# A change to a kernel

A Trainium2 kernel in Tile for eight cores. Each change is traced through the code before it is run; then its result is given, and at the end why.

## The inputs

From the reference program:

~~~python
D_MODEL = 1024
BATCH = 1
SEQ = 512
DEPTH = 2
N_MIXERS = 2
N_GLA_LAYERS = (DEPTH + 1) // 2
N_ATTN_LAYERS = DEPTH // 2
GRID_W = 64
GLA_HEADS = 4
GLA_KEY_DIM = D_MODEL // 2
GLA_VAL_DIM = D_MODEL
GLA_DK = GLA_KEY_DIM // GLA_HEADS
GLA_DV = GLA_VAL_DIM // GLA_HEADS
GLA_GATE_RANK = 16
GLA_GATE_NORMALIZER = 16.0
GLA_CHUNK = 64
GLA_IN_DIM = 2 * GLA_KEY_DIM + 2 * GLA_VAL_DIM + 2 * GLA_GATE_RANK
ATTN_HEAD_DIM = 128
ATTN_Q_HEADS = D_MODEL // ATTN_HEAD_DIM
ATTN_KV_HEADS = 2
ATTN_GROUP = ATTN_Q_HEADS // ATTN_KV_HEADS
ATTN_QKV_DIM = (ATTN_Q_HEADS + 2 * ATTN_KV_HEADS) * ATTN_HEAD_DIM
QUERY_BLOCK = 128
ROPE_THETA = 10000.0
ROPE_PAIRS_PER_AXIS = ATTN_HEAD_DIM // 4
D_FF = 2816
CONV_WIDTH = 3
NORM_EPS = 1e-6
kernel_name = 'hybrid_gla_gqa2drope_convffn_encoder'
_drawn_inputs = setup_float32
def setup_float32(seed: int = 0) -> dict:
    key = jax.random.key(0)
    ks = jax.random.split(key, 20)
    nrm = lambda k, shape, s: jax.random.normal(k, shape, jnp.float32) * s
    NG, NA = N_GLA_LAYERS, N_ATTN_LAYERS
    return {
        'x': nrm(ks[0], (BATCH, SEQ, D_MODEL), 1.0),
        'norm_mix': 1.0 + nrm(ks[1], (DEPTH, D_MODEL), 0.01),
        'norm_ffn': 1.0 + nrm(ks[2], (DEPTH, D_MODEL), 0.01),
        'gla_w_in': nrm(ks[3], (NG, D_MODEL, GLA_IN_DIM), D_MODEL ** -0.5),
        'gla_w_gate_up_f': nrm(ks[4], (NG, GLA_GATE_RANK, GLA_KEY_DIM), GLA_GATE_RANK ** -0.5),
        'gla_b_gate_f': nrm(ks[5], (NG, GLA_KEY_DIM), 0.1),
        'gla_w_gate_up_b': nrm(ks[6], (NG, GLA_GATE_RANK, GLA_KEY_DIM), GLA_GATE_RANK ** -0.5),
        'gla_b_gate_b': nrm(ks[7], (NG, GLA_KEY_DIM), 0.1),
        'gla_norm': 1.0 + nrm(ks[8], (NG, GLA_DV), 0.01),
        'gla_w_out': nrm(ks[9], (NG, GLA_VAL_DIM, D_MODEL), GLA_VAL_DIM ** -0.5),
        'attn_w_qkv': nrm(ks[10], (NA, D_MODEL, ATTN_QKV_DIM), D_MODEL ** -0.5),
        'attn_q_norm': 1.0 + nrm(ks[11], (NA, ATTN_HEAD_DIM), 0.01),
        'attn_k_norm': 1.0 + nrm(ks[12], (NA, ATTN_HEAD_DIM), 0.01),
        'attn_w_out': nrm(ks[13], (NA, ATTN_Q_HEADS * ATTN_HEAD_DIM, D_MODEL),
                          (ATTN_Q_HEADS * ATTN_HEAD_DIM) ** -0.5),
        'ffn_w_up': nrm(ks[14], (DEPTH, D_MODEL, 2 * D_FF), D_MODEL ** -0.5),
        'ffn_w_conv': nrm(ks[15], (DEPTH, CONV_WIDTH, 2 * D_FF), CONV_WIDTH ** -0.5),
        'ffn_b_conv': nrm(ks[16], (DEPTH, 2 * D_FF), 0.01),
        'ffn_w_down': nrm(ks[17], (DEPTH, D_FF, D_MODEL), D_FF ** -0.5),
    }
def setup_float32(seed=0):
    import zlib
    import numpy as np
    out = dict(_drawn_inputs(seed))
    spreads = {}
    factors = {'norm_mix': 4.313,
     'norm_ffn': 5.795,
     'gla_b_gate_f': 2.853,
     'gla_b_gate_b': 2.903,
     'gla_norm': 8.0,
     'attn_q_norm': 38.552,
     'attn_k_norm': 45.035,
     'ffn_b_conv': 16.48}
    for name, (base, spread) in spreads.items():
        noise = np.random.default_rng([zlib.crc32(name.encode()), seed]).standard_normal(out[name].shape)
        drawn = base * np.exp(spread * noise) if base else spread * noise
        out[name] = __import__('jax').numpy.asarray(drawn.astype(out[name].dtype))
    for name, factor in factors.items():
        out[name] = (out[name] * factor).astype(out[name].dtype)
    return out
def setup_inputs():
    return {k: jnp.asarray(v).astype(jnp.bfloat16) for k, v in setup_float32(0).items()}
~~~

## The kernel

This version passes the check below. Parts that the changes do not touch are left out, as marked.

~~~python
import numpy as np
import ml_dtypes
import concourse.bass as bass
from concourse import mybir
F32 = mybir.dt.float32
F16 = mybir.dt.float16
BF = mybir.dt.bfloat16
U8 = mybir.dt.uint8
AF = mybir.ActivationFunctionType
ALU = mybir.AluOpType
MESH = ("core_a", "core_b", "hbm")
S, D, NQ = 512, 1024, 4
HT = 256
EPS = 1e-6
ASC = 1.0 / 16.0
def input_shard_spec():
    head = ("core_a", "core_b")
    return {
        "ffn_w_down": (None, MESH, None),
        "gla_w_gate_up_f": (None, None, head),
        "gla_w_gate_up_b": (None, None, head),
        "gla_b_gate_f": (None, head),
        "gla_b_gate_b": (None, head),
        "gla_norm": (None, "hbm"),
    }
def _consts():
    p = np.arange(128)
    rot = np.zeros((128, 128), np.float32)
    for d in range(64):
        rot[d + 64, d] = -1.0
        rot[d, d + 64] = 1.0
    le = (p[:, None] <= p[None, :]).astype(np.float32)
    ge = (p[:, None] >= p[None, :]).astype(np.float32)
    mf = (p <= 63).astype(np.float32)[:, None]
    mb = (p >= 64).astype(np.float32)[:, None]
    tri = np.concatenate([le - mf, ge - mb, mf - le, mb - ge, mf, mb, -mf, -mb], 1).astype(np.float16)
    t = np.arange(S)
    inv = 10000.0 ** (-np.arange(32, dtype=np.float64) / 32)
    ang = np.concatenate([(t // 64)[:, None] * inv, (t % 64)[:, None] * inv], 1).T
    ang = np.concatenate([ang, ang], 0)
    cs = np.concatenate([np.cos(ang), np.sin(ang)], 1).astype(np.float32)
    return tri, rot.astype(np.float16), cs, (1.0 - le).astype(np.uint8)
def kernel(tc, ins, outs):
    nc = tc.nc
    out = outs[0]
    V, A, G, PE, SP = nc.vector, nc.scalar, nc.gpsimd, nc.tensor, nc.sync
    tri_n, rot_n, cs_n, cm_n = _consts()
    tri_d = nc.inline_tensor(tri_n, name="c_tri")
    rot_d = nc.inline_tensor(rot_n, name="c_rot")
    cs_d = nc.inline_tensor(cs_n, name="c_cs")
    cm_d = nc.inline_tensor(cm_n, name="c_cm")
    pid = SP.partition_id()
    GR = [list(range(8))]
    from contextlib import ExitStack
    with ExitStack() as st:
        cp = st.enter_context(tc.sbuf_pool(name="cp", bufs=1))
        ps = st.enter_context(tc.psum_pool(name="ps", bufs=8))
        POOLQ = {}
        def T(shape, dt, name):
            return cp.tile(shape, dt, name=name)
        def Q(shape, dt, name):
            return POOLQ["q"].tile(shape, dt, name=name)
        def W(shape, dt, tag, bufs=2):
            return POOLQ["q"].tile(shape, dt, name=tag, tag=tag, bufs=bufs)
        def P(shape=(128, 512), dt=F32):
            return ps.tile(list(shape), dt, name="pp", tag="pp")
        gst = ExitStack()
        POOLQ["q"] = gst.enter_context(tc.sbuf_pool(name="gp", bufs=1))
        w_in = ins["gla_w_in"][0].rearrange("(c p) n -> p c n", p=128)
        wr = Q([128, 8, 32], BF, "wr")
        stg = T([32, 128], BF, "stg")
        A.dma_start(out=stg[0:16, :], in_=ins["norm_mix"].rearrange("a (c p) -> (a c) p", p=128))
        A.dma_start(out=wr[:], in_=w_in[:, :, 3072:3104])
        A.preload_act_table_set("natural_log_exp_and_others")
        xo = T([64, D], BF, "xo")
        SP.dma_start(out=xo[:], in_=ins["x"][0].rearrange("(h n) d -> h n d", h=2)[:, bass.ds(pid * 32, 32), :])
        zz = T([128, 512], BF, "zz")
        V.memset(zz[:], 0.0)
# ... lines 79 to 81 left out
        V.memset(wup_g[:], 0.0)
        rT = T([33, S], F16, "rT")
        V.memset(rT[32:33, :], 1.0)
        wq = Q([128, 8, 128], BF, "wq")
        wk_ = Q([128, 8, 128], BF, "wk_")
        SP.dma_start(out=wq[:], in_=w_in[:, :, bass.ds(hd * 128, 128)])
        SP.dma_start(out=wk_[:], in_=w_in[:, :, bass.ds(hd * 128 + 512, 128)])
        SP.dma_start(out=wup_g[0:16, 0, :], in_=ins["gla_w_gate_up_f"][0])
        SP.dma_start(out=wup_g[16:32, 1, :], in_=ins["gla_w_gate_up_b"][0])
        SP.dma_start(out=wup_g[32:33, 0, :], in_=ins["gla_b_gate_f"][:, :])
        SP.dma_start(out=wup_g[32:33, 1, :], in_=ins["gla_b_gate_b"][:, :])
        SP.dma_start(out=stg2[0:1, :], in_=ins["gla_norm"][:, :])
        identf = T([128, 128], F32, "identf")
        G.memset(identf[:], 1.0)
        G.affine_select(out=identf[:], in_=identf[:], pattern=[[-1, 128]], compare_op=ALU.is_equal, fill=0.0, base=0, channel_multiplier=1)
        cbf = T([128, 128], BF, "cbf")
        G.tensor_copy(cbf[:], identf[:])
        identh = T([128, 128], F16, "identh")
        onesb = T([128, 128], BF, "onesb")
        G.memset(onesb[:], 1.0)
# ... lines 102 to 105 left out
        G.dma_start(out=stg2[1:2, :], in_=ins["attn_q_norm"][:, :])
        G.dma_start(out=stg2[2:3, :], in_=ins["attn_k_norm"][:, :])
        G.dma_start(out=stg[16:32, :], in_=ins["norm_ffn"].rearrange("a (c p) -> (a c) p", p=128))
        G.tensor_copy(identh[:], identf[:])
        lsc = T([128, 1], F32, "lsc")
        G.memset(lsc[:], -0.5 * float(np.log(128.0)))
        def gate(dst, src):
            G.tensor_copy(dst, src)
        wv = Q([128, 8, 128], BF, "wv")
        wg = Q([128, 8, 128], BF, "wg")
        tri = Q([128, 516], F16, "tri")
        cm = Q([128, 128], U8, "cm")
        wo1 = cp.tile([128, 8, D], BF, name="wo1", tag="wo")
        wu, wd, cvt = [None, None], [None, None], [None, None]
        def load_ffn(i, src_gate=None):
            wu[i] = T([128, 8, 2, 352], BF, f"wu{i}")
            if src_gate is not None:
                gate(wu[i][0:1, 0, 1, 0:1], src_gate)
            src = ins["ffn_w_up"][i].rearrange("(c p) n -> p c n", p=128)
            for q in range(2):
                for a in (1, 0):
                    SP.dma_start(out=wu[i][:, 4 * q:4 * q + 4, a, :], in_=src[:, 4 * q:4 * q + 4, bass.ds(pid * 352 + a * 2816, 352)])
        def load_wd(i, src_gate=None):
            wd[i] = T([128, 3, D], BF, f"wd{i}")
            if src_gate is not None:
                gate(wd[i][0:1, 0, 0:1], src_gate)
            for q in range(2):
                SP.dma_start(out=wd[i][:, q, :], in_=ins["ffn_w_down"][i, 128 * q:128 * q + 128, :])
            SP.dma_start(out=wd[i][0:96, 2, :], in_=ins["ffn_w_down"][i, 256:352, :])
        kvh = pid // 4
        wqkv = T([128, 8, 384], BF, "wqkv")
        wq_src = ins["attn_w_qkv"][0].rearrange("(c p) n -> p c n", p=128)
        rotm = T([128, 128], F16, "rotm")
        ro = T([128, 8, 2, 32], BF, "ro")
        rog = T([128, 8, 2, 32], F32, "rog")
        hq = [T([128, 2, S], F16, f"hq{q}") for q in range(NQ)]
        h3 = [T([128, 2, S], F16, f"h3{q}") for q in range(NQ)]
        hall = [None] + [[T([128, 4, S], F16, f"hall{i}{q}") for q in range(2)] for i in (1, 2)]
        NR = [2, 4]
        rec = [[[T([128, 8, 8 // NR[h], 32], F16, f"rec{i}{h}{q}") for q in range(NR[h])] for h in range(2)] for i in range(2)]
        rat = [T([128, 8, 32], BF, f"rat{h}") for h in range(2)]
        oall_t = T([128, 8, 512], BF, "oall")
        oall = [[oall_t[64 * h + 32 * q:64 * h + 32 * q + 32] for q in range(2)] for h in range(2)]
        vec = T([128, 40], F32, "vec")
        nm = lambda i: vec[:, 8 * i:8 * i + 8]
        nf = lambda i: vec[:, 16 + 8 * i:24 + 8 * i]
        cv = [T([128, 6, 4], F32, f"cv{i}") for i in range(2)]
        for i in range(2):
            G.memset(cv[i][:], 0.0)
        cc = st.enter_context(tc.collective(
            replica_groups=GR, sems=44,
            shared_outs=[rT[0:32, :]] + oall[0] + oall[1] + [t[:] for l in [[ro, rog], h3, hq, rat] + hall[1:] + rec[0] + rec[1] for t in l]))
        sems = list(cc.sems)
        def bcast(dst, src, kind, pat):
            s = sems.pop(0)
            inc = cc.remote_dma_broadcast_einops(dst, src, remote_sem=s, **{kind: pat})
            cc.wait_inc(s, inc, acquire=[dst])
        def a2a(dst, src):
            bcast(dst, src, "rearrange", "R p S f -> S p R f")
        def gather(dst, src):
            bcast(dst, src, "repeat", "R p f -> S p R f")
        def gather_h(dst, src):
            bcast(dst.rearrange("p c (r t) -> p c r t", t=32), src, "repeat", "R p c t -> S p c R t")
        def gather_q(dst, src):
            bcast(dst[:].rearrange("p c (h r t) -> p c h r t", h=2, t=32), src.rearrange("p c (h t) -> p c h t", h=2), "repeat", "R p c h t -> S p c h R t")
        ENG = mybir.EngineType
        st.enter_context(tc.manual_schedule(engines={ENG.PE, ENG.Pool, ENG.SP}))
        def warm(n, src=None):
            p = P()
            for k in range(n):
                PE.matmul(p[:], lhsT=onesb[:], rhs=zz[:] if src is None else src, start=(k == 0), stop=(k == n - 1))
        f2 = lambda t: t[:].rearrange("p a b -> p (a b)")
        warm(9)
        ssa = Q([64, 4], F32, "ssa")
        j1 = Q([64, 512], BF, "ja")
        j2 = Q([64, 512], BF, "jb")
        A.activation(j1[:], xo[:, 0:512], AF.Square, accum_out=ssa[:, 0:1])
        V.scalar_tensor_tensor(out=j2[:], in0=xo[:, 512:1024], scalar=1.0, in1=xo[:, 512:1024], op0=ALU.mult, op1=ALU.mult, accum_out=ssa[:, 1:2])
        V.tensor_add(ssa[:, 2:3], ssa[:, 0:1], ssa[:, 1:2])
        A.activation(ssa[:, 3:4], ssa[:, 2:3], AF.Ln, bias=epsT[0:64, :], scale=1.0 / D)
        A.activation(ssa[:, 3:4], ssa[:, 3:4], AF.Exp, scale=-0.5)
        dg = Q([64, 64], F16, "dg")
        V.tensor_scalar(dg[:], cbf[0:64, 0:64], ssa[:, 3:4], None, op0=ALU.mult)
        pv = P()
        PE.matmul(pv[:, 0:16], lhsT=stg[0:16, :], rhs=cbf[0:16, 0:16], start=True, stop=True)
        V.tensor_copy(vec[:, 0:16], pv[:, 0:16])
        ph = P((128, 8, 64))
        for c in range(8):
            PE.matmul(ph[:, c, :], lhsT=xo[:, c * 128:(c + 1) * 128], rhs=dg[:], start=True, stop=True)
        hs0 = Q([128, 8, 64], F16, "hs0")
        for q in range(NQ):
            V.tensor_tensor(hs0[:, 2 * q:2 * q + 2, :], ph[:, 2 * q:2 * q + 2, :], vec[:, 2 * q:2 * q + 2].unsqueeze(2).to_broadcast([128, 2, 64]), op=ALU.mult)
        prr = P()
        for c in range(8):
            PE.matmul(prr[0:32, 0:64], lhsT=wr[:, c, :], rhs=hs0[:, c, :], start=(c == 0), stop=(c == 7))
        rs = Q([32, 64], F16, "rs")
        V.tensor_copy(rs[:], prr[0:32, 0:64])
        for q in range(NQ):
            if q == NQ - 1:
                bcast(rT[0:32, :].rearrange("p (h r t) -> p h r t", h=2, t=32), rs[:].rearrange("p (h t) -> p h t", h=2), "repeat", "R p h t -> S p h R t")
            gather_q(h3[q], hs0[:, 2 * q:2 * q + 2, :])
        warm(2, f2(hs0))
        h0 = [h3[c // 2][:, c % 2, :] for c in range(8)]
        g3 = h3[NQ - 2][0:1, 0, 0:1]
        gate(wv[0:1, 0, 0:1], g3)
        SP.dma_start(out=wv[:], in_=w_in[:, :, bass.ds(pid * 128 + 1024, 128)])
        SP.dma_start(out=tri[:], in_=tri_d[:])
        SP.dma_start(out=wg[:], in_=w_in[:, :, bass.ds(pid * 128 + 2048, 128)])
        SP.dma_start(out=cm[:], in_=cm_d[:])
# ... lines 215 to 222 left out
        def conv_mm(i):
            p = P()
            for m in range(6):
                a, k = divmod(m, 3)
                w = 128 if k < 2 else 96
                PE.matmul(p[0:w, m * 4:m * 4 + 4], lhsT=cvt[i][:, a, k * 128:k * 128 + w], rhs=cbf[0:4, 0:4], start=True, stop=True)
            return p
        def conv_evac(i, p):
            for m in range(6):
                w = 128 if m % 3 < 2 else 96
                V.tensor_scalar(cv[i][0:w, m, :], p[0:w, m * 4:m * 4 + 4], ASC if m < 3 else 1.0, None, op0=ALU.mult)
# ... lines 234 to 236 left out
        def pj(p, w, q, m=128):
            for c in (2 * q, 2 * q + 1):
                PE.matmul(p[0:m, :], lhsT=w[:, c, :], rhs=h0[c], start=(c == 0), stop=(c == 7))
# ... lines 240 to 254 left out
        V.scalar_tensor_tensor(out=zas[0][:], in0=zm(0), scalar=-2.0, in1=pzs[0][:], op0=ALU.mult, op1=ALU.add)
# ... lines 256 to 271 left out
        def vmm0(i):
            for c in range(8):
                PE.matmul(pvn[:, i, :], lhsT=h0[c][:, i * 128:(i + 1) * 128], rhs=wv[:, c, :], start=(c == 0), stop=(c == 7))
# ... lines 275 to 293 left out
        A.activation(f2(ki[0]), f2(pb[0]), AF.Exp, scale=1.0 / 16)
        A.activation(f2(ki[1]), f2(pb[1]), AF.Exp, scale=1.0 / 16)
        A.activation(f2(ep[0]), f2(pb[0]), AF.Exp, scale=-1.0 / 16)
        A.activation(f2(ep[1]), f2(pb[1]), AF.Exp, scale=-1.0 / 16)
# ... lines 298 to 316 left out
        CH = [[0, 1, 2], [3, 2, 1]]
        def ktr(d):
            pt = P((128, 4, 128))
            for n in CH[d]:
                PE.transpose(pt[:, n, :], ki[d][:, n, :], identf[:])
            A.copy(kin[d][:, d:d + 3, :], pt[:, d:d + 3, :])
        def scores(d):
            p = P((128, 4, 128))
            for n in range(4):
                PE.matmul(p[:, n, :], lhsT=ki[d][:, n, :], rhs=qd[d][:, n, :], start=True, stop=True)
            pa.append(p)
        def kvs(d):
            p = P((128, 4, 128))
            for n in CH[d]:
                PE.matmul(p[:, n, :], lhsT=kin[d][:, n, :], rhs=vb[:, n, :], start=True, stop=True)
            pkv.append(p)
        pa, pkv = [], []
        def state(d, k):
            n = CH[d][k]
            nx = n + 1 if d == 0 else n - 1
            if k == 0:
                V.tensor_tensor(Sp[d][:, 1 - d:4 - d, :], pkv[d][:, d:d + 3, :], Rx[:, d, d:d + 3].unsqueeze(2).to_broadcast([128, 3, 128]), op=ALU.mult)
            else:
                V.scalar_tensor_tensor(out=Sp[d][:, nx, :], in0=Sp[d][:, n, :], scalar=Rx[:, d, n:n + 1], in1=Sp[d][:, nx, :], op0=ALU.mult, op1=ALU.add)
# ... lines 341 to 362 left out
        V.scalar_tensor_tensor(out=f2(gg), in0=pg[:], scalar=vec[:, 32:33], in1=f2(gs), op0=ALU.mult, op1=ALU.mult)
# ... lines 364 to 366 left out
        for ns in ((0, 1), (2, 3)):
            po = P((128, 2, 128))
            terms = [(0, n) for n in ns if n > 0] + [(1, n) for n in reversed(ns) if n < 3]
            for d, n in terms:
                PE.matmul(po[:, n - ns[0], :], lhsT=Sp[d][:, n, :], rhs=qd[d][:, n, :], start=((d, n) == terms[0]), stop=False)
            pos.append((ns, po))
        for ns, po in pos:
            b = ns[0]
            for n in ns:
                PE.matmul(po[:, n - b, :], lhsT=vn[:, n, :], rhs=att[:, n, :], start=False, stop=(n == ns[1]))
            sl = slice(b * 128, b * 128 + 256)
            h = b // 2
            st_ = lambda ap: ap.rearrange("p (s t) -> p s t", t=32)
            A.activation(so[:, :, h, :], st_(f2(po)), AF.Square)
            V.tensor_mul(sog[:, :, h, :], st_(f2(po)), st_(f2(gg)[:, sl]))
        for d_, s_ in ((ro, so), (rog, sog)):
            a2a(d_[:].rearrange("p r h t -> p r (h t)"), s_[:].rearrange("p r h t -> p r (h t)"))
        cvp = conv_mm(0)
        conv_evac(0, cvp)
        conv_evac(1, conv_mm(1))
        gla.close()
        load_wd(0, rog[0:1, 0, 0, 0:1])
        warm(4)
        gst.close()
        POOLQ["q"] = st.enter_context(tc.sbuf_pool(name="lp", bufs=1, reuse_waits="tile"))
        def rstd_from(psum_ap, n, shape, name):
            r = W(shape, F32, name)
            A.activation(r[:], psum_ap, AF.Ln, bias=epsT[:], scale=1.0 / n)
            A.activation(r[:], r[:], AF.Exp, scale=-0.5)
            return r
        def resid(xo_):
            ps_ = []
            for q in range(2):
                p = P((128, 4, 32))
                PE.matmul(p[:], lhsT=identf[:], rhs=xo_[q], start=True, stop=False)
                ps_.append(p)
            return ps_
        def out_proj(wo, on, ps_, name, norm, mid=None):
            xs = []
            for q in range(2):
                p = ps_[q]
                if q == 1 and mid is not None:
                    mid()
                for j in range(4):
                    jj = q * 4 + j
                    for r in range(8):
                        PE.matmul(p[:, j, :], lhsT=wo[:, r, jj * 128:(jj + 1) * 128], rhs=on[:, r, :], start=False, stop=(j == 3 and r == 7))
                sq = W([128, 4, 32], BF, f"sq{q}")
                A.activation(sq[:], p[:], AF.Square)
                x = T([128, 4, 32], F32, f"{name}{q}")
                V.tensor_copy(x[:], p[:])
                xs.append(x[:])
                norm.feed(x, sq)
            return xs
        f3 = lambda ap: ap.rearrange("p a b -> p (a b)")
        class Norm:
            def __init__(self, wv_, dst, h):
                self.wv, self.dst, self.h = wv_, dst, h
                self.p = P()
                self.sq, self.xw = [], []
            def feed(self, x, sq=None):
                q = len(self.sq)
                if sq is None:
                    sq = W([128, 4, 32], BF, f"sq{q}")
                    A.activation(sq[:], x[:], AF.Square)
                xw = W([128, 4, 32], F32, f"xw{q}")
                G.tensor_tensor(xw[:], x[:], self.wv[:, 4 * q:4 * q + 4].unsqueeze(2).to_broadcast([128, 4, 32]), op=ALU.mult)
                self.sq.append(sq)
                self.xw.append(xw)
            def finish(self, fill=0):
                self.compute(fill)
                self.send()
            def compute(self, fill=0, newton=False):
                for q in range(2):
                    for c in range(4):
                        PE.matmul(self.p[:, 0:32], lhsT=onesb[:], rhs=self.sq[q][:, c, :], start=(q == 0 and c == 0), stop=(q == 1 and c == 3))
                if fill:
                    warm(fill)
                if newton:
                    xv = W([128, 32], F32, "nx")
                    V.tensor_scalar(xv[:], self.p[:, 0:32], 1.0 / D, EPS, op0=ALU.mult, op1=ALU.add)
                    yi = W([128, 32], mybir.dt.int32, "ny")
                    V.tensor_scalar(yi[:], xv[:].bitcast(mybir.dt.int32), 1, None, op0=ALU.logical_shift_right)
                    V.tensor_scalar(yi[:], yi[:], -1, 0x5F3759DF, op0=ALU.mult, op1=ALU.add)
                    r = yi[:].bitcast(F32)
                    for k in range(2):
                        na = W([128, 32], F32, "na")
                        G.tensor_tensor(na[:], r, r, op=ALU.mult)
                        G.tensor_tensor(na[:], na[:], xv[:], op=ALU.mult)
                        G.tensor_scalar(na[:], na[:], -0.5, 1.5, op0=ALU.mult, op1=ALU.add)
                        nb = W([128, 32], F32, "nb")
                        G.tensor_tensor(nb[:], na[:], r, op=ALU.mult)
                        r = nb[:]
                else:
                    r = rstd_from(self.p[:, 0:32], D, [128, 32], "rn")[:]
                self.r = r
            def send(self):
                hs = W([128, 8, 32], F16, "hs")
                for q in range(2):
                    V.tensor_tensor(hs[:, 4 * q:4 * q + 4, :], self.xw[q][:], self.r.unsqueeze(1).to_broadcast([128, 4, 32]), op=ALU.mult)
                    gather_h(self.dst[q][:, :, self.h * HT:(self.h + 1) * HT], hs[:, 4 * q:4 * q + 4, :])
        sqv = ro[:].rearrange("p (h two) a t -> p h two (a t)", two=2)
        p = P((128, 4, 64))
        for k in range(2):
            PE.matmul(p[:], lhsT=onesb[:], rhs=sqv[:, :, k, :], start=(k == 0), stop=(k == 1))
        res = []
        for q in range(NQ):
            px = P((128, 2, 64))
            for j in range(2):
                PE.matmul(px[:, j, :], lhsT=xo[:, (2 * q + j) * 128:(2 * q + j + 1) * 128], rhs=cbf[0:64, 0:64], start=(j == 0), stop=False)
            res.append(px)
        warm(2)
        r = rstd_from(p[:], 256, [128, 4, 64], "rg")
        on = W([128, 8, 64], F16, "on", bufs=1)
        onv = on[:].rearrange("p (h two) t -> p h two t", two=2)
        rgv = rog[:].rearrange("p (h two) a t -> p h two (a t)", two=2)
        for k in range(2):
            V.tensor_tensor(onv[:, :, k, :], rgv[:, :, k, :], r[:], op=ALU.mult)
        x1f = T([128, 8, 64], F32, "x1f")
        x1 = [[x1f[:, 4 * q:4 * q + 4, 32 * h:32 * h + 32] for q in range(2)] for h in range(2)]
        x2, x3 = [None, None], [None, None]
        pn = P()
        sqs, xws = [], []
        def ssq_q(q):
            for c in range(2):
                PE.matmul(pn[:, 0:64], lhsT=onesb[:], rhs=sqs[q][:, c, :], start=(q == 0 and c == 0), stop=(q == NQ - 1 and c == 1))
        for q in range(NQ):
            p = res[q]
            for j in range(2):
                jj = q * 2 + j
                for r_ in range(8):
                    PE.matmul(p[:, j, :], lhsT=wo1[:, r_, jj * 128:(jj + 1) * 128], rhs=on[:, r_, :], start=False, stop=(j == 1 and r_ == 7))
            sq = W([128, 2, 64], BF, f"sq1{q}", bufs=1)
            A.activation(sq[:], p[:], AF.Square)
            V.tensor_copy(x1f[:, 2 * q:2 * q + 2, :], p[:])
            xw = W([128, 2, 64], F32, f"xw1{q}", bufs=1)
            G.tensor_tensor(xw[:], x1f[:, 2 * q:2 * q + 2, :], nf(0)[:, 2 * q:2 * q + 2].unsqueeze(2).to_broadcast([128, 2, 64]), op=ALU.mult)
            sqs.append(sq)
            xws.append(xw)
            if q > 1:
                ssq_q(q - 2)
        ssq_q(2)
        ssq_q(3)
        warm(6)
        r = rstd_from(pn[:, 0:64], D, [128, 64], "rn1")
        hs = W([128, 8, 64], F16, "hs1", bufs=1)
        for q in range(NQ):
            V.tensor_tensor(hs[:, 2 * q:2 * q + 2, :], xws[q][:], r[:].unsqueeze(1).to_broadcast([128, 2, 64]), op=ALU.mult)
            gather_q(hq[q], hs[:, 2 * q:2 * q + 2, :])
        warm(2, f2(hs))
        cst = Q([128, 2 * S], F32, "cst")
        cosT = cst[:, 0:S]
        sinT = cst[:, S:2 * S]
        wo2l = []
        wo2 = cp.tile([128, 8, D], BF, name="wo2", tag="wo")
        wo2l.append(wo2)
        g0 = hq[3][0:1, 0, S - 1:S]
        gate(wqkv[0:1, 0, 128:129], g0)
        SP.dma_start(out=wqkv[:, :, 128:256], in_=wq_src[:, :, bass.ds(kvh * 128 + 1024, 128)])
        gate(wqkv[0:1, 0, 0:1], g0)
        SP.dma_start(out=wqkv[:, :, 0:128], in_=wq_src[:, :, bass.ds(pid * 128, 128)])
        gate(wqkv[0:1, 0, 256:257], g0)
        SP.dma_start(out=wqkv[:, :, 256:384], in_=wq_src[:, :, bass.ds(kvh * 128 + 1280, 128)])
        SP.dma_start(out=rotm[:], in_=rot_d[:])
        gate(cst[0:1, 0:1], g0)
        SP.dma_start(out=cst[:], in_=cs_d[:])
        wosrc2 = ins["attn_w_out"][0].rearrange("(c p) n -> p c n", p=128)
        def load_wo2(qs, g):
            for q in qs:
                gate(wo2l[0][0:1, 2 * q, 0:1], g)
                SP.dma_start(out=wo2l[0][:, 2 * q:2 * q + 2, :], in_=wosrc2[:, 2 * q:2 * q + 2, :])
        load_wo2([0], g0)
        def ffn(i, hl, hook_b, hook_a1, hook_a2, hook_a3):
            c_ = cv[i]
            tc.keep_in_program_order(A.preload_act_table_set("silu_and_others"))
            man = ExitStack()
            man.enter_context(tc.manual_schedule(engines={ENG.DVE, ENG.Activation}))
            acts = [Q([128, S], F16, f"act{i}{k}") for k in range(3)]
            kw = [128, 128, 96]
            def up(p, k, a, lo, hi, o=0):
                w = kw[k]
                for c in range(8):
                    PE.matmul(p[0:w, o:o + hi - lo], lhsT=wu[i][:, c, a, k * 128:k * 128 + w], rhs=hl[c][:, lo:hi], start=(c == 0), stop=(c == 7))
            us, sgs = {}, {}
            def conv_id(h, k, a, pu):
                w, m = kw[k], a * 3 + k
                u = W([128, HT], F32, f"u{a}", bufs=2)
                us[a] = u
                A.activation(u[0:w, :], pu[a][0:w, h:h + HT], AF.Identity, bias=c_[0:w, m, 3:4], scale=c_[0:w, m, 1:2])
            def acc0(h, k, a, pu):
                w, m, f = kw[k], a * 3 + k, 1 - h
                V.scalar_tensor_tensor(out=us[a][0:w, f:HT], in0=pu[a][0:w, 0:HT - f], scalar=c_[0:w, m, 0:1], in1=us[a][0:w, f:HT], op0=ALU.mult, op1=ALU.add)
            def acc1(h, k, a, pu):
                w, m, l = kw[k], a * 3 + k, HT - h
                V.scalar_tensor_tensor(out=us[a][0:w, 0:l], in0=pu[a][0:w, 1 + h:1 + h + l], scalar=c_[0:w, m, 2:3], in1=us[a][0:w, 0:l], op0=ALU.mult, op1=ALU.add)
            def silu(k):
                w = kw[k]
                sgs[0] = W([128, HT], F32, "sg", bufs=2)
                A.activation(sgs[0][0:w, :], us[1][0:w, :], AF.Silu)
            def amul(h, k):
                w = kw[k]
                (G if k < 2 else V).tensor_mul(acts[k][0:w, h * HT:(h + 1) * HT], us[0][0:w, :], sgs[0][0:w, :])
            def conv(h, k, pu):
                conv_id(h, k, 1, pu)
                conv_id(h, k, 0, pu)
                acc0(h, k, 1, pu)
                acc0(h, k, 0, pu)
                acc1(h, k, 1, pu)
                silu(k)
                acc1(h, k, 0, pu)
                amul(h, k)
            def dmm(h, pd, j, k, start, stop):
                PE.matmul(pd[:, j % 2, :], lhsT=wd[i][0:kw[k], k, j * 128:(j + 1) * 128], rhs=acts[k][0:kw[k], h * HT:(h + 1) * HT], start=start, stop=stop)
            snd = [[W([128, 8, 8 // NR[h], 32], F16, f"snd{h}{q}", bufs=1) for q in range(NR[h])] for h in range(2)]
            def evac(h, jp, pd):
                n = 4 // NR[h]
                q, o = jp // n, jp % n
                dst = snd[h][q][:, :, 2 * o:2 * o + 2, :].rearrange("p s c t -> p c s t")
                srcv = pd[:].rearrange("p c (s t) -> p c s t", t=32)
                if jp % 2 == 0:
                    A.copy(dst, srcv)
                else:
                    V.tensor_copy(dst, srcv)
                if o == n - 1:
                    a2a(rec[i][h][q][:].rearrange("p r c t -> p r (c t)"), snd[h][q][:].rearrange("p r c t -> p r (c t)"))
            pus = [{1: P(), 0: P()} for _ in range(3)]
            if hook_b is None:
                w = kw[0]
                for q in range(NQ):
                    for k in (0, 1):
                        for a in (1, 0):
                            for c in (2 * q, 2 * q + 1):
                                PE.matmul(pus[k][a][0:w, 0:HT + 1], lhsT=wu[i][:, c, a, k * 128:k * 128 + w], rhs=hl[c][:, 0:HT + 1], start=(c == 0), stop=(c == 7))
            else:
                for a in (1, 0):
                    up(pus[0][a], 0, a, 0, HT)
                up(pus[1][1], 1, 1, 0, HT)
                for a in (1, 0):
                    up(pus[0][a], 0, a, HT, HT + 1, HT)
                up(pus[1][0], 1, 0, 0, HT)
                for a in (1, 0):
                    up(pus[1][a], 1, a, HT, HT + 1, HT)
            conv(0, 0, pus[0])
            conv(0, 1, pus[1])
            for a in (1, 0):
                up(pus[2][a], 2, a, 0, HT + 1)
            conv(0, 2, pus[2])
            def down(h):
                pds = [P((128, 2, HT)) for _ in range(4)]
                for k in range(2):
                    for j in range(8):
                        dmm(h, pds[j // 2], j, k, j % 2 == 0 and k == 0, False)
                for j in range(8):
                    dmm(h, pds[j // 2], j, 2, False, j % 2 == 1)
                    if j % 2:
                        evac(h, j // 2, pds[j // 2])
            pu = {1: P(), 0: P()}
            for a in (1, 0):
                up(pu[a], 0, a, HT - 1, S)
            conv(1, 0, pu)
            down(0)
            pu = {1: P(), 0: P()}
            for a in (1, 0):
                up(pu[a], 1, a, HT - 1, S)
            conv(1, 1, pu)
            pu = {1: P(), 0: P()}
            up(pu[1], 2, 1, HT - 1, S)
            conv_id(1, 2, 1, pu)
            acc0(1, 2, 1, pu)
            hook_a1()
            acc1(1, 2, 1, pu)
            up(pu[0], 2, 0, HT - 1, S)
            conv_id(1, 2, 0, pu)
            silu(2)
            acc0(1, 2, 0, pu)
            hook_a2()
            acc1(1, 2, 0, pu)
            amul(1, 2)
            down(1)
            warm(3)
            hook_a3()
            man.close()
            if hook_b is None:
                tc.keep_in_program_order(A.preload_act_table_set("natural_log_exp_and_others"))
        def reduce_q(i, h, q):
            py = P((128, 4, 32))
            n = NR[h] // 2
            w = 4 // n
            for z in range(n):
                for r in range(8):
                    PE.matmul(py[:, z * w:(z + 1) * w, :], lhsT=identh[:], rhs=rec[i][h][q * n + z][:, r], start=(r == 0), stop=(r == 7))
            return py
        def ffn_reduce(h, xt, name, norm):
            xs = []
            for q in range(2):
                py = reduce_q(0, h, q)
                xn = T([128, 4, 32], F32, f"{name}{q}")
                V.scalar_tensor_tensor(out=xn[:], in0=py[:], scalar=1.0 / ASC, in1=xt[q], op0=ALU.mult, op1=ALU.add)
                xs.append(xn[:])
                norm.feed(xn)
            return xs
        nA = []
        def red_a1():
            load_wo2([1, 2], rec[0][0][1][0:1, 0, 0, 0:1])
            nA.append(Norm(nm(1), hall[1], 0))
            x2[0] = ffn_reduce(0, x1[0], "x2a", nA[0])
        def red_a2():
            nA[0].compute(newton=True)
        ffn(0, [hq[c // 2][:, c % 2, :] for c in range(8)], None, red_a1, red_a2, lambda: nA[0].send())
        hl = hall[1]
        attn = ExitStack()
        attn.enter_context(tc.manual_schedule(engines={ENG.DVE, ENG.Activation}))
        kT = Q([128, S], F16, "kT")
        qT = Q([128, S], F16, "qT")
        va = Q([128, 4, 128], BF, "va")
        rq = W([128, 4], F32, "rq", bufs=1)
        nrq = W([128, 4], F32, "nrq", bufs=1)
        def proj(cols, h):
            p = P()
            for c in range(8):
                PE.matmul(p[:, 0:HT], lhsT=wqkv[:, c, cols:cols + 128], rhs=hl[c // 4][:, c % 4, h * HT:(h + 1) * HT], start=(c == 0), stop=(c == 7))
            return p
        def vproj(h):
            p = P((128, 2, 128))
            for i in range(2):
                t0 = h * HT + i * 128
                for c in range(8):
                    PE.matmul(p[:, i, :], lhsT=hl[c // 4][:, c % 4, t0:t0 + 128], rhs=wqkv[:, c, 256:384], start=(c == 0), stop=(c == 7))
            return p
        class Prep:
            def __init__(self, h):
                self.h, self.sl = h, slice(h * HT, (h + 1) * HT)
            def k1(self, pk):
                h = self.h
                self.sqk = W([128, HT], BF, f"sqk{h}", bufs=1)
                self.kw = W([128, HT], F16, f"kw{h}", bufs=1)
                A.activation(self.kw[:], pk[:, 0:HT], AF.Copy, scale=vec[:, 34:35])
                A.activation(self.sqk[:], pk[:, 0:HT], AF.Square)
            def k2(self):
                self.prk = P()
                PE.matmul(self.prk[:, 0:HT], lhsT=rotm[:], rhs=self.kw[:], start=True, stop=True)
                self.pss = P()
                PE.matmul(self.pss[:, 0:HT], lhsT=onesb[:], rhs=self.sqk[:], start=True, stop=True)
                self.t1k = W([128, HT], F32, "u1", bufs=2)
                G.tensor_tensor(self.t1k[:], self.kw[:], cosT[:, self.sl], op=ALU.mult)
            def k3(self):
                self.k3a()
                self.k3b()
            def k3a(self):
                t2k = W([128, HT], F32, "u0", bufs=2)
                V.tensor_tensor(t2k[:], self.prk[:, 0:HT], sinT[:, self.sl], op=ALU.mult)
                self.rk = W([128, HT], F32, "sg")
                A.activation(self.rk[:], self.pss[:, 0:HT], AF.Ln, bias=epsT[:], scale=1.0 / 128)
                A.activation(self.rk[:], self.rk[:], AF.Exp, scale=-0.5)
                V.tensor_add(self.t1k[:], self.t1k[:], t2k[:])
            def k3b(self):
                V.tensor_tensor(kT[:, self.sl], self.t1k[:], self.rk[:], op=ALU.mult)
            def q1(self, pq):
                h = self.h
                self.pq = pq
                self.qw = W([128, HT], F16, f"qw{h}", bufs=1)
                A.activation(self.qw[:], pq[:, 0:HT], AF.Copy, scale=vec[:, 33:34])
            def q1b(self):
                self.sqq = W([128, HT], BF, f"sqq{self.h}", bufs=1)
                A.activation(self.sqq[:], self.pq[:, 0:HT], AF.Square)
            def q2(self):
                self.prq = P()
                PE.matmul(self.prq[:, 0:HT], lhsT=rotm[:], rhs=self.qw[:], start=True, stop=True)
                self.t1q = W([128, HT], F32, "u1", bufs=2)
                G.tensor_tensor(self.t1q[:], self.qw[:], cosT[:, self.sl], op=ALU.mult)
            def q3a(self):
                self.t2q = W([128, HT], F32, "u0", bufs=2)
                V.tensor_tensor(self.t2q[:], self.prq[:, 0:HT], sinT[:, self.sl], op=ALU.mult)
            def q3b(self):
                V.tensor_add(qT[:, self.sl], self.t1q[:], self.t2q[:])
            def q4(self):
                self.psq = P()
                for i in range(2):
                    PE.matmul(self.psq[:, i:i + 1], lhsT=self.sqq[:, i * 128:(i + 1) * 128], rhs=onesb[:, 0:1], start=True, stop=True)
            def q5(self):
                h = self.h
                A.activation(rq[:, 2 * h:2 * h + 2], self.psq[:, 0:2], AF.Ln, bias=epsT[:], scale=1.0 / 128)
                A.activation(rq[:, 2 * h:2 * h + 2], rq[:, 2 * h:2 * h + 2], AF.Exp, scale=-0.5, bias=lsc[:])
                G.tensor_scalar(nrq[:, 2 * h:2 * h + 2], rq[:, 2 * h:2 * h + 2], -1.0, None, op0=ALU.mult)
        a_, b_ = Prep(0), Prep(1)
        nrm = Norm(nm(1), hall[1], 1)
# ... lines 753 to 788 left out
        def score(i):
            psc.append(P())
            PE.matmul(psc[i][:], lhsT=qT[:, i * 128:(i + 1) * 128], rhs=kT[:], start=True, stop=True)
        def smax(i):
            V.reduce_max(mx[i][:, 0:1], psc[i][:], axis=mybir.AxisListType.X)
        def sexp(i):
            V.tensor_mul(mx[i][:, 1:2], mx[i][:, 0:1], nrq[:, i:i + 1])
            A.activation(pr_[i][:], psc[i][:], AF.Exp, bias=mx[i][:, 1:2], scale=rq[:, i:i + 1], accum_out=mx[i][:, 2:3])
        def sdiag(i):
            V.reciprocal(mx[i][:, 3:4], mx[i][:, 2:3])
            V.tensor_scalar(dga[i][:], cbf[:], mx[i][:, 3:4], None, op0=ALU.mult)
        def ptr(i):
            p = P((128, 4, 128))
            for kb in range(4):
                PE.matmul(p[:, kb, :], lhsT=pr_[i][:, kb * 128:(kb + 1) * 128], rhs=dga[i][:], start=True, stop=True)
            return p
        def pv_mm(po, i):
            for kb in range(4):
                PE.matmul(po[:, (i % 2) * 128:(i % 2 + 1) * 128], lhsT=va[:, kb, :], rhs=pT[i][:, kb, :], start=(kb == 0), stop=(kb == 3))
# ... lines 808 to 815 left out
        b_.q5()
        warm(3)
        A.copy(va[:, 2:4, :], pv_[:])
        sdiag(0)
        p0 = ptr(0)
        sdiag(1)
        p1 = ptr(1)
        warm(1)
        V.tensor_copy(pT[0][:], p0[:])
        A.copy(pT[1][:], p1[:])
        smax(2)
        sexp(2)
# ... lines 828 to 834 left out
        V.tensor_copy(f2(oat[0]), poA[:, 0:256])
        a2a(rat[0][:], oat[0][:])
        sdiag(2)
        p2 = ptr(2)
        sdiag(3)
        p3 = ptr(3)
        A.copy(pT[2][:], p2[:])
        V.tensor_copy(pT[3][:], p3[:])
        nrm = Norm(nf(1), hall[2], 0)
        def send_b():
            poB = P()
            pv_mm(poB, 2)
            pv_mm(poB, 3)
            V.tensor_copy(f2(oat[1]), poB[:, 0:256])
            a2a(rat[1][:], oat[1][:])
        x3[0] = out_proj(wo2l[0], rat[0], resA, "x3a", nrm, send_b)
        attn.close()
        nrm.finish(fill=2)
        nrm = Norm(nf(1), hall[2], 1)
        x3[1] = out_proj(wo2l[0], rat[1], resB, "x3b", nrm)
        nrm.finish(fill=2)
        outv = out[0].rearrange("(h r p) d -> h p r d", h=2, p=32)
        def out_q(h, q):
            py = reduce_q(1, h, q)
            t = Q([128, 4, 32], BF, f"x4b{h}{q}")
            V.scalar_tensor_tensor(out=t[:], in0=py[:], scalar=1.0 / ASC, in1=x3[h][q], op0=ALU.mult, op1=ALU.add)
            return t
        def out_tr(h, q, t):
            pt = P((128, 512), BF)
            for c in range(4):
                PE.transpose(pt[0:32, c * 128:(c + 1) * 128], t[:, c, :], cbf[:])
            os_ = os_t[64 * h + 32 * q:64 * h + 32 * q + 32, :]
            if (h, q) == (1, 0):
                V.tensor_copy(os_, pt[0:32, :])
            else:
                A.copy(os_, pt[0:32, :])
            gather(oall[h][q], os_)
        def out_dma(eng, h, q):
            eng.dma_start(out=outv[h][:, :, q * 512:(q + 1) * 512], in_=oall[h][q])
        x4 = []
        os_t = Q([128, 512], BF, "os")
        def out_a1():
            x4.extend([out_q(0, 0), out_q(0, 1)])
        def out_a2():
            out_tr(0, 0, x4[0])
            out_tr(0, 1, x4[1])
        def out_a3():
            for q in range(2):
                gate(oall[0][q][0:1, 0, 0:1], oall[0][q][0:1, 0, 0:1])
                out_dma(SP, 0, q)
        ffn(1, [hall[2][c // 4][:, c % 4, :] for c in range(8)], True, out_a1, out_a2, out_a3)
        t0 = out_q(1, 0)
        t1 = out_q(1, 1)
        out_tr(1, 0, t0)
        out_dma(SP, 1, 0)
        out_tr(1, 1, t1)
        out_dma(SP, 1, 1)
~~~

## The check

Each version is built for the chip and then run in the instruction-level simulator with its race detector on. The run must end, and the outputs must be finite and agree with the reference within bounds. A version can fail by a data race, a semaphore race, a deadlock, NaN or inf, wrong values, a read of memory that it has not written, or a refusal by the build. The simulator fills memory that was never written with NaN and refuses most reads of bytes that still belong to an earlier tile. Tile gives a tile its slot at its first write; tiles of one tag take their slots in the order in which the code first writes them, while other ready work may be reordered; a deadlock over slots is found when the kernel is built.

## Change 1, to the kernel above

~~~diff
--- before.py
+++ after.py
@@ -39,12 +39,17 @@
     ang = np.concatenate([(t // 64)[:, None] * inv, (t % 64)[:, None] * inv], 1).T
     ang = np.concatenate([ang, ang], 0)
     cs = np.concatenate([np.cos(ang), np.sin(ang)], 1).astype(np.float32)
-    return tri, rot.astype(np.float16), cs, (1.0 - le).astype(np.uint8)
+    e = np.zeros((128, 2, 32), np.float16)
+    for i in range(128):
+        for a in range(2):
+            e[i, a, 16 * a + i % 16] = 1.0
+    return e, tri, rot.astype(np.float16), cs, (1.0 - le).astype(np.uint8)
 def kernel(tc, ins, outs):
     nc = tc.nc
     out = outs[0]
     V, A, G, PE, SP = nc.vector, nc.scalar, nc.gpsimd, nc.tensor, nc.sync
-    tri_n, rot_n, cs_n, cm_n = _consts()
+    e_n, tri_n, rot_n, cs_n, cm_n = _consts()
+    e_d = nc.inline_tensor(e_n, name="c_e")
     tri_d = nc.inline_tensor(tri_n, name="c_tri")
     rot_d = nc.inline_tensor(rot_n, name="c_rot")
     cs_d = nc.inline_tensor(cs_n, name="c_cs")
@@ -136,13 +141,15 @@
         wqkv = T([128, 8, 384], BF, "wqkv")
         wq_src = ins["attn_w_qkv"][0].rearrange("(c p) n -> p c n", p=128)
         rotm = T([128, 128], F16, "rotm")
+        esum = T([128, 2, 32], F16, "esum")
         ro = T([128, 8, 2, 32], BF, "ro")
         rog = T([128, 8, 2, 32], F32, "rog")
         hq = [T([128, 2, S], F16, f"hq{q}") for q in range(NQ)]
         h3 = [T([128, 2, S], F16, f"h3{q}") for q in range(NQ)]
         hall = [None] + [[T([128, 4, S], F16, f"hall{i}{q}") for q in range(2)] for i in (1, 2)]
         NR = [2, 4]
-        rec = [[[T([128, 8, 8 // NR[h], 32], F16, f"rec{i}{h}{q}") for q in range(NR[h])] for h in range(2)] for i in range(2)]
+        rec = [[[T([128, 8, 8 // NR[h], 32], F16, f"rec{h}{q}") for q in range(NR[h])] for h in range(2)]]
+        rtk = [[[T([128, 512], F16, f"rtk{h}{q}{a}") for a in range(2)] for q in range(2)] for h in range(2)]
         rat = [T([128, 8, 32], BF, f"rat{h}") for h in range(2)]
         oall_t = T([128, 8, 512], BF, "oall")
         oall = [[oall_t[64 * h + 32 * q:64 * h + 32 * q + 32] for q in range(2)] for h in range(2)]
@@ -154,7 +161,7 @@
             G.memset(cv[i][:], 0.0)
         cc = st.enter_context(tc.collective(
             replica_groups=GR, sems=44,
-            shared_outs=[rT[0:32, :]] + oall[0] + oall[1] + [t[:] for l in [[ro, rog], h3, hq, rat] + hall[1:] + rec[0] + rec[1] for t in l]))
+            shared_outs=[rT[0:32, :]] + oall[0] + oall[1] + [t[:] for l in [[ro, rog], h3, hq, rat] + hall[1:] + rec[0] + rtk[0] + rtk[1] for t in l]))
         sems = list(cc.sems)
         def bcast(dst, src, kind, pat):
             s = sems.pop(0)
@@ -415,8 +422,10 @@
                 A.activation(sq[:], p[:], AF.Square)
                 x = T([128, 4, 32], F32, f"{name}{q}")
                 V.tensor_copy(x[:], p[:])
-                xs.append(x[:])
                 norm.feed(x, sq)
+                xh = T([128, 4, 32], F16, f"{name}h{q}")
+                G.tensor_scalar(xh[:], x[:], ASC, None, op0=ALU.mult)
+                xs.append(xh)
             return xs
         f3 = lambda ap: ap.rearrange("p a b -> p (a b)")
         class Norm:
@@ -528,6 +537,7 @@
         gate(wqkv[0:1, 0, 256:257], g0)
         SP.dma_start(out=wqkv[:, :, 256:384], in_=wq_src[:, :, bass.ds(kvh * 128 + 1280, 128)])
         SP.dma_start(out=rotm[:], in_=rot_d[:])
+        SP.dma_start(out=esum[:], in_=e_d[:])
         gate(cst[0:1, 0:1], g0)
         SP.dma_start(out=cst[:], in_=cs_d[:])
         wosrc2 = ins["attn_w_out"][0].rearrange("(c p) n -> p c n", p=128)
@@ -565,7 +575,11 @@
                 A.activation(sgs[0][0:w, :], us[1][0:w, :], AF.Silu)
             def amul(h, k):
                 w = kw[k]
-                (G if k < 2 else V).tensor_mul(acts[k][0:w, h * HT:(h + 1) * HT], us[0][0:w, :], sgs[0][0:w, :])
+                o, a, b = acts[k][0:w, h * HT:(h + 1) * HT], us[0][0:w, :], sgs[0][0:w, :]
+                if i == 1:
+                    o = o.rearrange("p (two s t) -> p s two t", two=2, t=16)
+                    a, b = (z.rearrange("p (s two t) -> p s two t", two=2, t=16) for z in (a, b))
+                (G if k < 2 else V).tensor_mul(o, a, b)
             def conv(h, k, pu):
                 conv_id(h, k, 1, pu)
                 conv_id(h, k, 0, pu)
@@ -577,7 +591,10 @@
                 amul(h, k)
             def dmm(h, pd, j, k, start, stop):
                 PE.matmul(pd[:, j % 2, :], lhsT=wd[i][0:kw[k], k, j * 128:(j + 1) * 128], rhs=acts[k][0:kw[k], h * HT:(h + 1) * HT], start=start, stop=stop)
-            snd = [[W([128, 8, 8 // NR[h], 32], F16, f"snd{h}{q}", bufs=1) for q in range(NR[h])] for h in range(2)]
+            if i == 0:
+                snd = [[W([128, 8, 8 // NR[h], 32], F16, f"snd{h}{q}", bufs=1) for q in range(NR[h])] for h in range(2)]
+            else:
+                snd = [[[Q([128, 512], F16, f"snt{h}{q}{a}") for a in range(2)] for q in range(2)] for h in range(2)]
             def evac(h, jp, pd):
                 n = 4 // NR[h]
                 q, o = jp // n, jp % n
@@ -611,7 +628,28 @@
             for a in (1, 0):
                 up(pus[2][a], 2, a, 0, HT + 1)
             conv(0, 2, pus[2])
+            def down_t(h):
+                parts = [(q, a, lo, n) for q in range(2) for a in range(2)
+                         for lo, n in (((0, 256), (256, 256)) if h == 1 and q == 1 and a == 1 else ((0, 512),))]
+                pds = [P() for _ in parts]
+                def mm(z, k):
+                    q, a, lo, n = parts[z]
+                    PE.matmul(pds[z][:, 0:n], lhsT=acts[k][0:kw[k], h * HT + a * 128:h * HT + a * 128 + 128], rhs=wd[i][0:kw[k], k, q * 512 + lo:q * 512 + lo + n], start=(k == 0), stop=(k == 2))
+                for k in range(2):
+                    for z in range(len(parts)):
+                        mm(z, k)
+                for z, (q, a, lo, n) in enumerate(parts):
+                    mm(z, 2)
+                    dst = snd[h][q][a][:, lo:lo + n]
+                    if z % 2 == 0:
+                        A.copy(dst, pds[z][:, 0:n])
+                    else:
+                        V.tensor_copy(dst, pds[z][:, 0:n])
+                    if lo + n == 512:
+                        bcast(rtk[h][q][a][:], snd[h][q][a][:], "rearrange", "R (S t) f -> S (R t) f")
             def down(h):
+                if i == 1:
+                    return down_t(h)
                 pds = [P((128, 2, HT)) for _ in range(4)]
                 for k in range(2):
                     for j in range(8):
@@ -643,7 +681,6 @@
             acc1(1, 2, 0, pu)
             amul(1, 2)
             down(1)
-            warm(3)
             hook_a3()
             man.close()
             if hook_b is None:
@@ -852,40 +889,42 @@
         nrm.finish(fill=2)
         nrm = Norm(nf(1), hall[2], 1)
         x3[1] = out_proj(wo2l[0], rat[1], resB, "x3b", nrm)
-        nrm.finish(fill=2)
+        nrm.finish(fill=1)
         outv = out[0].rearrange("(h r p) d -> h p r d", h=2, p=32)
-        def out_q(h, q):
-            py = reduce_q(1, h, q)
-            t = Q([128, 4, 32], BF, f"x4b{h}{q}")
-            V.scalar_tensor_tensor(out=t[:], in0=py[:], scalar=1.0 / ASC, in1=x3[h][q], op0=ALU.mult, op1=ALU.add)
-            return t
-        def out_tr(h, q, t):
-            pt = P((128, 512), BF)
-            for c in range(4):
-                PE.transpose(pt[0:32, c * 128:(c + 1) * 128], t[:, c, :], cbf[:])
-            os_ = os_t[64 * h + 32 * q:64 * h + 32 * q + 32, :]
-            if (h, q) == (1, 0):
-                V.tensor_copy(os_, pt[0:32, :])
+        os_t = Q([128, 512], BF, "os")
+        def osv(h, q):
+            return os_t[64 * h + 32 * q:64 * h + 32 * q + 32, :]
+        def out_x(h, q, lo, n):
+            p = P()
+            for c in range(lo // 128, (lo + n) // 128):
+                PE.matmul(p[0:32, c * 128 - lo:c * 128 - lo + 128], lhsT=x3[h][q][:, c, :], rhs=identh[:], start=(c * 128 == lo), stop=False)
+            return p
+        def out_s(p, h, q, a, lo, n):
+            PE.matmul(p[0:32, 0:n], lhsT=esum[:, a, :], rhs=rtk[h][q][a][:, lo:lo + n], start=False, stop=(a == 1))
+        def out_e(on_act, p, h, q, lo, n):
+            dst = osv(h, q)[:, lo:lo + n]
+            if on_act:
+                A.activation(dst, p[0:32, 0:n], AF.Copy, scale=1.0 / ASC)
             else:
-                A.copy(os_, pt[0:32, :])
-            gather(oall[h][q], os_)
+                V.tensor_scalar(dst, p[0:32, 0:n], 1.0 / ASC, None, op0=ALU.mult)
         def out_dma(eng, h, q):
             eng.dma_start(out=outv[h][:, :, q * 512:(q + 1) * 512], in_=oall[h][q])
-        x4 = []
-        os_t = Q([128, 512], BF, "os")
         def out_a1():
-            x4.extend([out_q(0, 0), out_q(0, 1)])
-        def out_a2():
-            out_tr(0, 0, x4[0])
-            out_tr(0, 1, x4[1])
-        def out_a3():
             for q in range(2):
-                gate(oall[0][q][0:1, 0, 0:1], oall[0][q][0:1, 0, 0:1])
+                p = out_x(0, q, 0, 512)
+                for a in range(2):
+                    out_s(p, 0, q, a, 0, 512)
+                out_e(q == 0, p, 0, q, 0, 512)
+                gather(oall[0][q], osv(0, q))
                 out_dma(SP, 0, q)
-        ffn(1, [hall[2][c // 4][:, c % 4, :] for c in range(8)], True, out_a1, out_a2, out_a3)
-        t0 = out_q(1, 0)
-        t1 = out_q(1, 1)
-        out_tr(1, 0, t0)
-        out_dma(SP, 1, 0)
-        out_tr(1, 1, t1)
-        out_dma(SP, 1, 1)
+                ffn(1, [hall[2][c // 4][:, c % 4, :] for c in range(8)], True, out_a1, lambda: None, lambda: None)
+        pieces = [(q, lo) for q in range(2) for lo in (0, 256)]
+        pp_ = [out_x(1, q, lo, 256) for q, lo in pieces]
+        for q in range(2):
+            for a in range(2):
+                for z in (2 * q, 2 * q + 1):
+                    out_s(pp_[z], 1, q, a, pieces[z][1], 256)
+            for z in (2 * q, 2 * q + 1):
+                out_e(z % 2 == 0, pp_[z], 1, q, pieces[z][1], 256)
+            gather(oall[1][q], osv(1, q))
+            out_dma(SP, 1, q)
~~~

### Trace

1. Hunks in order.
- `_consts` builds `e` of shape [128, 2, 32] in fp16 and returns it first; `kernel` unpacks five names and makes `e_d`.
- New tile `esum` (128 bytes a partition). `rec` loses its `i = 1` half. `rtk[h][q][a]` appears: eight tiles [128, 512] fp16.
- `shared_outs` swaps `rec[1]` for `rtk[0] + rtk[1]`.
- `out_proj` returns fp16 tiles `xh = x * ASC`, written by Pool, in place of the fp32 slices.
- One more SP load, `esum`.
- `amul` permutes its columns for `i == 1`.
- `snd` for `i == 1` becomes eight Q tiles `snt...`. `down_t` is new, and `down` branches to it.
- `warm(3)` after `down(1)` goes; one `finish(fill=2)` becomes `fill=1`.
- `out_q` and `out_tr` go. `osv`, `out_x`, `out_s` and `out_e` come, `out_a1` is rewritten, the call `ffn(1, ...)` moves, and a new tail uses four PSUM tiles of tag `pp`.

2. The constants. Return order `e, tri, rot, cs, cm` against `e_n, tri_n, rot_n, cs_n, cm_n`: five on each side, same order. `e[i, a, 16*a + i % 16]` for i = 0, 17, 127 with a = 1 sets columns 16, 17 and 31, all below 32. The load `SP.dma_start(out=esum[:], in_=e_d[:])` has shapes [128, 2, 32] on both sides and fp16 on both, so no cast is asked of an SP queue.

3. Space. The removed `rec[1]` held 2 x 2048 + 4 x 1024 = 8192 bytes a partition; `rtk` adds 8 x 1024 = 8192. The names `rec{h}{q}` stay distinct from `rtk{h}{q}{a}`. Net growth from these is zero. `xh` adds four tiles of 256 bytes. The eight `snt` tiles would add 8192 bytes, but only where `ffn` runs with `i == 1`. The whole total cannot be formed, since lines are left out.

4. Does `out_proj` still feed its users? `norm.feed(x, sq)` takes the fp32 `x`, as before. `G.tensor_scalar(xh[:], x[:], ASC, None, op0=ALU.mult)` reads and writes SBUF only, so the rule that GpSimd cannot touch PSUM is kept. `xs` now holds tiles, and `x3[h][q][:, c, :]` indexes one as [128, 32]. The product `lhsT=x3[..][:, c, :]` with `rhs=identh[:]` is fp16 with fp16 and gives [32, 128], the transpose of the scaled residual. `identh` is written by `G.tensor_copy(identh[:], identf[:])`. No fault here.

5. Semaphores. Each `bcast` pops one of 44. The printed calls before FFN 1 are 1 for `rT`, 4 for `h3`, 2 for `ro` and `rog`, 4 for `hq`, 6 for `rec[0]`, 2 for `rat`, 4 for `hall[2]` and 2 for `hall[1]` half 0. The second half of `hall[1]` must come from omitted lines. With 2 for that, 8 for `rtk` and 4 for `oall` the count is 39, which fits 44.

6. `down_t`, taken as if called. For h = 0 `parts` has four entries, each 512 columns; for h = 1 it has five, the last one split 256 and 256. A 512-column fp32 output is exactly one 2 KiB bank. `start=(k == 0)` opens each tile once in its own bank, `stop` comes at k = 2. The send condition `lo + n == 512` holds once per (q, a), giving four sends per half. The pattern `R (S t) f -> S (R t) f` with S = 8 and t = 16 takes 128 partitions to 128. Nothing inside this routine decides the outcome; the question becomes who calls it.

7. Who calls `ffn(1, ...)`? The old text had it at eight spaces, in the body of `kernel`. The new lines read, with their indentation:
`        def out_a1():`
`            for q in range(2):`
`                p = out_x(0, q, 0, 512)`
and at the end of the loop body
`                out_dma(SP, 0, q)`
`                ffn(1, [hall[2][c // 4][:, c % 4, :] for c in range(8)], True, out_a1, lambda: None, lambda: None)`.
The `ffn(1` line stands at sixteen spaces, level with `out_dma(SP, 0, q)`. It is therefore a statement of the `for` loop inside `out_a1`. The next line, `        pieces = ...`, is back at eight spaces.

8. Does anything else start `out_a1`? It is named only in its own `def` and as an argument of the `ffn(1` call inside itself. The other printed call is `ffn(0, ..., None, red_a1, red_a2, lambda: nA[0].send())`, whose hooks do not mention it. The omitted blocks all precede the definition of `out_a1` and lie outside this tail. So defining `out_a1` emits no instruction, and control goes straight on to `pieces`.

9. What is then missing from the program? No `up`, `conv` or `down_t` for `i == 1`; no `snt` tile; none of the eight `bcast(rtk[h][q][a][:], ...)`; no `gather(oall[0][q], ...)`; no `out_dma(SP, 0, q)`. The last `hall[2]` sends still run and have no later reader.

10. The tail by hand. `pieces = [(0, 0), (0, 256), (1, 0), (1, 256)]`. `out_x(1, 0, 0, 256)` writes columns 0 to 255 of its PSUM rows 0 to 31 from `x3[1][0]`, for c = 0, 1, with start at c = 0: written data, valid. `out_x(1, 1, 256, 256)` does c = 2, 3 likewise. Then q = 0, a = 0, z = 0: `out_s(pp_[0], 1, 0, 0, 0, 256)` issues
`PE.matmul(p[0:32, 0:n], lhsT=esum[:, a, :], rhs=rtk[h][q][a][:, lo:lo + n], start=False, ...)`
with rhs `rtk[1][0][0][:, 0:256]`, 128 partitions of fp16.

11. Who wrote `rtk[1][0][0]`? The tile is created with `T(...)`, and nothing memsets it. `shared_outs` names it as a destination for remote writes but moves no data. The only writer in the text is the `bcast` inside `down_t`, which step 9 removes on every core, since all eight run one program. No local or remote write precedes the read, and no wait is attached to it. The read is of bytes never written, which the simulator holds as NaN. The middle read (q = 0, a = 1, z = 1) and the last (q = 1, a = 1, z = 3, `rtk[1][1][1][:, 256:512]`) fare the same.

12. What follows if that read were let through? The NaN would enter `p`, pass `out_e` into `os_t`, go through `gather(oall[1][q], osv(1, q))` and reach output rows 256 to 511. Rows 0 to 255 would never be written, as `out_dma(SP, 0, q)` is not emitted. Both lie downstream of the read in step 10.

13. Other hazards of the tail. Four `pp` tiles are open at once from eight, each with one accumulation group, so no `start` clears another group's bits. `out_e` alternates ScalarE and VectorE on separate banks. The DMA reads `oall[1][q]` after its gather. No deadlock shows.

14. Weighing. The fault is certain on every schedule: the second FFN is defined into a hook that is never called, and the tail's `out_s` then reads `rtk[1]`, which has no writer. A builder that rejects a tile with no first write, or a NaN report from the matmul, are nearby ways for the same fault to surface; the unwritten first half of the output comes later. The forecast is a read of memory never written.

Verdict before the run: it reads memory that it has not written, or goes out of bounds (chance of passing: 2 in 100).

### Result

The version read memory that it had not written, or went out of bounds.

~~~text
concourse.bass_interp.WorkerFailure: Worker process crashed during simulation: 1 (exit code 1), 2 (exit code 1), 3 (exit code 1), 4 (exit code 1), 5 (exit code 1), 6 (exit code 1), 7 (exit code 1), 8 (exit code 1)
Worker 1 raised RuntimeError: Attempt to read data for sbuf tensor rtk100_178 (id: 54) accessed memory that's uninitialized
(The other workers' errors are in this exception's `raised`, and on stderr.)
~~~

## Trying a fix

Steps 7 and 11 already found it: `rtk100` in the message is `rtk[1][0][0]`, the operand of the tail's first `out_s`; `_178` and id 54 are the tool's own numbering. The repair must make `kernel` itself call `ffn(1, ...)`, after `out_a1` is defined and before `pieces`.

~~~diff
--- before.py
+++ after.py
@@ -918,5 +918,5 @@
                 gather(oall[0][q], osv(0, q))
                 out_dma(SP, 0, q)
-                ffn(1, [hall[2][c // 4][:, c % 4, :] for c in range(8)], True, out_a1, lambda: None, lambda: None)
+        ffn(1, [hall[2][c // 4][:, c % 4, :] for c in range(8)], True, out_a1, lambda: None, lambda: None)
         pieces = [(q, lo) for q in range(2) for lo in (0, 256)]
         pp_ = [out_x(1, q, lo, 256) for q, lo in pieces]
~~~

At eight spaces the second FFN runs once: its broadcasts write all eight `rtk` tiles and its hook sends output rows 0 to 255. The 39 sends counted in step 5 likely fit 44. Two risks were hidden until now: the eight `snt` tiles take 8192 bytes a partition beside `snd`, with a total that left-out lines hide, and the column order made by `amul` must match `esum`. Chance of passing: 85 in 100.

The patched version passed the check.

The pass confirms that the moved call cures the fault: FFN 1 now writes `rtk` and its hook stores rows 0 to 255. It also settles the forecast's two open risks, space and column order, for this version, though it prints no total. No order is added and nothing of the change is given up. The patched version was not run on a chip, and the change's other hunks were not tested one by one.

## Why change 1 failed

The deciding rule is the checker's, from the message and the check's text: bytes that nothing has written may not be read. Listing a tile in `shared_outs` writes nothing, and `bcast` declares its wait through `cc.wait_inc` only when it is traced. With no send traced, no count is announced that a later read would wait for.

Before the change the `ffn(1, ...)` call stood in the body of `kernel`. Its `evac` sent to `rec[1]` ahead of the `out_q(1, ...)` reads, and `acquire=[dst]` made those reads wait.

A chip would be harmed too (not run): the tail would sum whatever bytes lay there, and the missing `out_dma(SP, 0, q)` leaves output rows 0 to 255 unstored. The code settles that.

The trace in hindsight. The forecast was right. Step 7 decided it, reading the indentation of the `ffn(1` line, step 8 confirmed that nothing calls `out_a1`, and step 11 named the tile. Recounts hold: 8192 bytes out and 8192 in, 39 semaphore slots once FFN 1 is traced (in the failing version its eight `rtk` sends and the two gathers of `out_a1` drop out, which leaves 29), 128 = 8 x 16 partitions. Step 5 took two sends of `hall[1]` from left-out lines, and step 3 left the space total open. The failing run got past the build without the `snt` tiles; the pass shows that they fit as well. The alternative in step 14, a builder that rejects a tile with no first write, did not occur.

To carry over. When a change rewrites a hook and moves the call that takes it as an argument, check the indentation of that call and find a caller for the hook outside its own body. Then find an executed writer for every buffer that the code after it reads.
